# A change to a kernel

A Trainium2 kernel in Tile. Each change is traced through the code before it is run; then its result is given, and at the end why.

## The inputs

From the reference program:

~~~python
D_MODEL = 1024
BATCH = 1
SEQ = 1024
DEPTH = 1
D_PLE = 256
CONV_WIDTH = 4
NORM_EPS = 1e-6
RG_WIDTH = D_MODEL // 2
RG_BLOCKS = 8
RG_BLOCK = RG_WIDTH // RG_BLOCKS
RG_C = 8.0
GDN_HEADS = 8
GDN_DK = 128
GDN_DV = 128
GDN_KEY = GDN_HEADS * GDN_DK
GDN_VAL = GDN_HEADS * GDN_DV
GDN_CHUNK = 64
S5_WIDTH = D_MODEL // 2
S5_GROUP = 16
S5_GROUPS = S5_WIDTH // S5_GROUP
S5_STATE = 64
D_MIX = RG_WIDTH + GDN_VAL + S5_WIDTH
N_IN = 2 * RG_WIDTH + 2 * GDN_KEY + 2 * GDN_VAL + 2 * GDN_HEADS + 2 * S5_WIDTH
kernel_name = 'hymba_style_rglru_gdn_s5_hybrid'
_first_inputs = setup_inputs
_narrow_inputs = setup_inputs
~~~

The reference program's inputs, by name, type and shape:

~~~text
x: float32 [1, 1024, 1024]
p: float32 [1, 1, 1024, 256]
norm_g: float32 [1, 1024]
w_in: float32 [1, 1024, 6160]
rg_conv_w: float32 [1, 4, 512]
rg_conv_b: float32 [1, 512]
rg_w_a: float32 [1, 8, 64, 64]
rg_b_a: float32 [1, 512]
rg_w_x: float32 [1, 8, 64, 64]
rg_b_x: float32 [1, 512]
rg_lambda: float32 [1, 512]
gdn_conv_w: float32 [1, 4, 3072]
gdn_a_log: float32 [1, 8]
gdn_dt_bias: float32 [1, 8]
gdn_norm_g: float32 [1, 128]
s5_a_re: float32 [1, 32, 64]
s5_a_im: float32 [1, 32, 64]
s5_b_re: float32 [1, 32, 64, 16]
s5_b_im: float32 [1, 32, 64, 16]
s5_c_re: float32 [1, 32, 16, 64]
s5_c_im: float32 [1, 32, 16, 64]
s5_d: float32 [1, 512]
s5_log_dt: float32 [1, 32]
s5_w_glu: float32 [1, 512, 512]
s5_b_glu: float32 [1, 512]
w_out: float32 [1, 2048, 1024]
ple_norm_g: float32 [1, 1024]
ple_w_gate: float32 [1, 1024, 1024]
ple_w_proj: float32 [1, 256, 1024]
final_norm_g: float32 [1024]
~~~

## The kernel

This version passes the check below. Parts that the changes do not touch are left out, as marked.

~~~python
import math
from bisect import insort
from contextlib import ExitStack
from inspect import isgenerator
import numpy as np
import concourse.bacc as bacc
import concourse.bass as bass
import concourse.tile as tile
from concourse import bass_utils, mybir
F32 = mybir.dt.float32
F32R = mybir.dt.float32r
AF = mybir.ActivationFunctionType
ALU = mybir.AluOpType
PSUM = bass.MemoryType.PSUM
DMA = "dma"
# ... lines 16 to 18 left out
P = 128
S = 1024
# ... lines 21 to 24 left out
HEADS = 8
# ... lines 26 to 31 left out
SLOTS = dict(raw=2, cy=1, kT=4, dec=2, AT=3, qT=2, AQ=2, vn=2, sz=2, XT=2, kd=1, on=1, sA=1, sW=1)
class Task:
    def __init__(self, gen, lane, room, ready, prio, after):
        self.gen, self.lane, self.room, self.ready, self.prio, self.after, self.done = gen, lane, room, ready, prio, after, False
        self.name = gen.__name__
class Trunk:
# ... lines 38 to 42 left out
    def __init__(self, tc, ins, out):
        self.tc, self.nc, self.i, self.out = tc, tc.nc, ins, out
        self.tasks, self.count, self.last = [], 0, {}
# ... lines 46 to 52 left out
    def now(self):
        return self.free.get(PE, 0.0)
    def pin(self, ins):
        prev = self.last.get(ins.engine)
# ... lines 57 to 59 left out
        self.last[ins.engine] = ins.name
# ... lines 61 to 93 left out
    def shares_port(self, ins, e, outs):
        tens = [z for z in ins.ins if hasattr(z, "bass_ap") and not (len(z.ap) > 1 and all(m == 1 for _, m in z.ap[1:]) and z is not ins.ins[0])]
# ... lines 96 to 99 left out
    def account(self):
        code = self.nc.cur_bb.bb.instructions
        last = 0.0
        for ins in code[self.seen:]:
# ... lines 104 to 112 left out
            ready = 0.0
            for w, t, r in acc:
                m = self.mem.get(t.name)
                if m is None:
                    m = self.mem[t.name] = {}
                    if hasattr(t, "tag"):
                        old = self.tags.setdefault(t.tag, [])
                        b = t.tag_meta.bufs
                        if len(old) >= b:
                            ready = max(ready, sorted(max(self.mem[z].values(), default=0.0) for z in old)[-b])
# ... lines 123 to 128 left out
                for (u, ww, a0, a1, b0, b1), end in m.items():
                    if (w != ww or w and a1 > 1) and a0 < p1 and p0 < a1 and b0 < f1 and f0 < b1:
                        ready = max(ready, end + self.lag(u, unit))
            n = 1
            for _, z in outs[0].ap[1:]:
                n *= z
            port = e in self.port and self.shares_port(ins, e, outs)
            if unit == DMA:
                q0, q1 = self.queue.get(e, (-9.0, 0.0))
                start = max(q1, ready + 1.3, q0 + 0.47)
                end = start + max(0.06, n * outs[0].ap[0][1] * 4 / 359e3)
                self.queue[e] = start, end
            else:
                start = max(self.free.get(e, 0.0), ready)
# ... lines 143 to 147 left out
                if e == PE:
                    if start - self.now > 1.9:
# ... lines 150 to 162 left out
            last = max(last, end + (0.91 if unit == DMA else 0.25))
        self.seen = len(code)
        self.late = max(self.late, last)
        return last
# ... lines 167 to 175 left out
    def ps(self, pool, shape, reads=1):
        t = pool.tile(shape, F32, name=self.names[pool])
        self.open[t.name] = [pool, reads]
        return t
    def room(self, pool, n=1):
        return sum(p is pool for p, _ in self.open.values()) + n <= self.bufs[pool]
    def spawn(self, gen, lane, after=(), room=None, prio=None):
        t = Task(gen, lane, room, self.account(), self.PRIO.get(gen.__name__, 0) if prio is None else prio, tuple(after))
# ... lines 184 to 186 left out
    def step(self, t):
        self.account()
        self.late = 0.0
        for a in t.after:
            t.ready = max(t.ready, a.ready)
        t.after = ()
        try:
            y = next(t.gen)
            if isinstance(y, tuple):
                t.lane, t.room = y
            else:
                t.lane, t.room = y or t.lane, None
        except StopIteration:
            t.done = True
            self.tasks.remove(t)
        self.account()
        t.ready = max(t.ready, self.late)
    def when(self, t):
        if not all(a.done for a in t.after):
            return None
        if t.room is not None and not (t.room() if callable(t.room) else self.room(t.room)):
            return None
        ready = max([t.ready] + [a.ready for a in t.after])
        e = {"v": DVE, "a": ACT, "g": POOL}.get(t.lane)
        return ready if e is None else max(ready, self.free.get(e, 0.0) - self.AHEAD[math.ceil(t.prio) + 1])
    def tick(self):
        self.account()
        side, go = 1, True
        while go:
            go = False
            for t in list(self.tasks):
# ... lines 218 to 220 left out
                if w is not None and w <= self.now:
# ... lines 222 to 225 left out
    def wait(self, cond):
        while not cond():
            self.tick()
            if not cond():
                self.free[PE] = max(self.now, min(z for z in map(self.when, self.tasks) if z is not None))
    def need(self, *tasks):
        self.wait(lambda: all(t.done for t in tasks))
    def slot(self, tag, shape, name, dtype=F32):
        return self.wk.tile(shape, dtype, name=name, tag=tag, bufs=SLOTS[tag])
# ... lines 235 to 252 left out
    def rsqrt(self, pool, x, n, tag, bufs=2):
# ... lines 254 to 262 left out
        for _ in range(3):
# ... lines 264 to 274 left out
    def rstd_of(self, pool, ss, scale, eps, n, tag, bufs=2):
# ... lines 276 to 294 left out
    def norm_x(self, hpool, sp, startup, key):
# ... lines 296 to 314 left out
        sq = [self.slot(tag, [P, 2, 512], "xsq") for tag in ("cy", "kd")]
        tots = []
        def squares(half, sums):
            for k in range(KB):
                yield "a", lambda: there[half, k] <= self.now and all(t.done for t in tots[:-1])
# ... lines 320 to 327 left out
        def scale(half, sums):
            yield "pe", lambda: len(sums) == KB - 1 and all(t.done and t.ready <= self.now for t in sums) and self.room(self.psg)
            ss = self.ps(self.psg, [P, 4])
# ... lines 331 to 340 left out
            yield "pe", self.psg
            rb = self.ps(self.psg, [P, 512], KB)
# ... lines 343 to 356 left out
        for half in range(2):
            sums = []
            self.spawn(squares(half, sums), "a", room=lambda half=half: there[half, 0] <= self.now)
            self.spawn(scale(half, sums), "pe", room=lambda sums=sums: len(sums) == KB - 1)
# ... lines 361 to 374 left out
    def take(self, key):
        self.need(self.wtask[key])
# ... lines 377 to 383 left out
    def psum(self):
        self.need(*self.drains[-2:-1])
        return self.psp.tile([P, 512], F32, name="pp")
    def project(self, blk, evac, room=None, then=None):
        whi, wlo = self.take(blk)
        for half in range(2):
# ... lines 390 to 397 left out
            self.drains.append(self.spawn(self.drain(ps, evac, half), "a", self.drains[-1:], room))
            if then:
                then(half)
    def project_conv(self, blk, wconv, bias, act=None, after=()):
# ... lines 402 to 404 left out
        self.rawbusy.append(lambda: all(t.done for t in out))
        y = self.slot("cy", [P, S], "cy")
        busy, out = self.cybusy, []
        def conv(half):
            sl = slice(512 * half, 512 * half + 512)
            yield "a", lambda: all(t.done for t in busy)
# ... lines 411 to 417 left out
            if act:
                yield "a", lambda: all(t.done for t in after)
# ... lines 420 to 428 left out
    def gates(self, pool, keep):
# ... lines 430 to 444 left out
        bT = self.slot("kT", [32, S], "baT")
        for half in range(2):
            sl = slice(512 * half, 512 * half + 512)
            yield "pe", lambda: not self.hleft[half] and self.room(self.psa)
            ps = self.ps(self.psa, [32, 512])
# ... lines 450 to 457 left out
        ps = self.ps(self.psc, [P, NT, 32])
# ... lines 459 to 510 left out
        ps = self.ps(self.psc, [P, 2, 64], 3)
# ... lines 512 to 534 left out
        self.grow = self.dram.tile([HEADS, S], F32, name="grow")
# ... lines 536 to 553 left out
    def rg_setup(self, cp):
        nc = self.nc
        self.rcw = self.load(cp, "rg_conv_w", [P, 4, 4])
        self.rcb = self.load(cp, "rg_conv_b", [P, 4])
        self.least = cp.tile([P, 1], F32, name="least")
        nc.gpsimd.memset(self.least, 1e-30)
        self.rba = self.load(cp, "rg_b_a", [P, 4])
        self.rbx = self.load(cp, "rg_b_x", [P, 4])
# ... lines 562 to 570 left out
    def rg_tile(self, i, after):
        xr, raw, cv = self.project_conv(i, self.rcw[:, i, :], self.rcb[:, i:i + 1])
        box = []
        t = self.spawn(self.rg_post(i, xr, box), "pe", after=cv + after, room=self.psa)
# ... lines 575 to 580 left out
    def rg_post(self, i, xr, box):
# ... lines 582 to 585 left out
        for w in range(2):
            ps = []
            for half in range(2):
                yield "pe", self.psa
                ps.append(self.ps(self.psa, [P, 512]))
# ... lines 591 to 596 left out
        T = self.slot("sz", [P, S], "rT")
# ... lines 598 to 615 left out
        yield "v", lambda: box and box[0].done
# ... lines 617 to 652 left out
    def s5_base(self, keep, pool):
# ... lines 654 to 662 left out
        T = lambda n: small[:, next(free), :]
# ... lines 664 to 666 left out
        dt, _, _ = yield from self.exp_acc(T, ldt)
# ... lines 668 to 745 left out
        for _ in range(3):
# ... lines 747 to 777 left out
    def s5_tables(self, i, pool, tabs):
# ... lines 779 to 781 left out
        gs = slice(8 * i, 8 * i + 8)
        sh = [P, 8, 16]
        w = pool.tile([P, 7] + sh[1:], F32, name="s_w", bufs=1)
        for z, n in enumerate(("s5_b_re", "s5_b_im", "s5_c_re", "s5_c_im")):
            nc.sync.dma_start(out=w[:, z], in_=self.i[n][:, gs, :])
# ... lines 787 to 790 left out
        G = self.slot("kT", [P, 8, 8, 16], "s_G")
        kr, ki = (a[:, gs].unsqueeze(2).to_broadcast(sh) for a in self.s5k)
        Aq, Bq, Ag, Bg = (a[:, gs, :] for a in self.s5p)
# ... lines 794 to 811 left out
        part = self.spawn(part_g(), "v", room=lambda: i == 0 or i - 1 in self.shifted)
        yield
        yield from q
        QT = self.slot("kT", [P, 8, P], "s_QT")
# ... lines 816 to 850 left out
        for q in range(2):
            pool_ = (self.psc, self.pso)[q]
            yield "pe", lambda: part.done and part.ready <= self.now and self.room(pool_)
# ... lines 854 to 861 left out
        v.tensor_tensor(out=Kp[:, :, 0:16], in0=Kp[:, :, 0:16], in1=self.dd[:, gs, :], op=ALU.add)
        tabs.extend((QT, Kp, Gf, C, Sn, R8[:, gs]))
# ... lines 864 to 874 left out
    def s5_gate(self, i):
# ... lines 876 to 884 left out
        self.rawbusy.append(lambda: sv.done)
    def s5_post(self, i, uP, tabs):
# ... lines 887 to 893 left out
        U = self.slot("kd", sh, "s_U")
# ... lines 895 to 910 left out
        for q in range(2):
            yield "pe", lambda: self.room(self.psg) or self.room(self.psa)
            pt = self.ps(self.psg if self.room(self.psg) else self.psa, [P, 4, P], 2)
# ... lines 914 to 946 left out
        for q in range(2):
            yield "pe", lambda: shifted.done and (self.room(self.psg) or self.room(self.psa))
            pt = self.ps(self.psg if self.room(self.psg) else self.psa, [P, 4, P])
# ... lines 950 to 968 left out
    def gdn_setup(self, cp):
        self.gcw = self.load(cp, "gdn_conv_w", [P, 24, 4])
        self.gng = self.load(cp, "gdn_norm_g", [P, 1])
        nc = self.nc
        self.adiag = self.dram.tile([HEADS, 4, NT, 32, 32], F32, name="adiag")
        self.xdiag = self.dram.tile([HEADS, 4, NT, 32, 32], F32, name="xdiag")
        self.decs = 0
        self.hd = [dict() for _ in range(HEADS)]
    def load_dec(self, h):
        yield "d", lambda: self.decs < SLOTS["dec"]
        self.decs += 1
        dec = self.slot("dec", [P, NT, P], "dec")
        self.nc.sync.dma_start(out=dec, in_=self.dec[h].rearrange("p (t i) -> p t i", t=NT))
        return dec
    def k_proj(self, h):
        nc, d = self.nc, self.hd[h]
        kT = d["kT"] = self.slot("kT", [P, S], "kT")
        def act(y, raw, sl):
            nc.scalar.activation(out=kT[:, sl], in_=y[:, sl], func=AF.Silu)
            yield
        y, raw, cv = self.project_conv(16 + h, self.gcw[:, 8 + h, :], None, act, self.posts[:3] if h < 2 else self.posts)
        d["k"] = self.spawn(self.k_post(h, cv), "d", after=cv[:1] + [self.decays[h]] + ([self.hd[h - 3]["levels"]] if h >= 3 else []))
    def sums(self, src, cv):
        nc = self.nc
        ss = self.tiny.tile([P, NT], F32, name="ss", bufs=2)
        for q in range(2):
            yield "pe", lambda: cv[q].done and cv[q].ready <= self.now and self.room(self.psg)
            pt = self.ps(self.psg, [P, 4, P], 4)
            self.transpose4(src, q, pt)
            yield "a"
            for k in range(4):
                nc.scalar.activation(out=pt[:, k, :], in_=pt[:, k, :], func=AF.Square, accum_out=ss[:, 4 * q + k:4 * q + k + 1])
        yield "v"
        return ss
    def products(self, pt, a, b, q):
        for k in range(4):
            sl = slice((4 * q + k) * P, (4 * q + k + 1) * P)
            self.mm(out=pt[:, k, :], lhsT=a[:, sl], rhs=b[:, sl], start=True, stop=True)
    def k_post(self, h, cv):
        nc, d = self.nc, self.hd[h]
        kT = d["kT"]
        hs = slice(h * NT, (h + 1) * NT)
# ... lines 1011 to 1018 stand in the diff
            self.products(pt, kT, kT, q)
            yield "v"
            for k in range(4):
                t = 4 * q + k
                nc.vector.scalar_tensor_tensor(out=AT[:, t, :], in0=pt[:, k, :], scalar=1.0, in1=self.ident,
                                               op0=ALU.mult, op1=ALU.mult, accum_out=ss[:, t:t + 1])
                if k == 1:
                    yield
        nc.vector.tensor_scalar(out=ss, in0=ss, scalar1=EPS, scalar2=None, op0=ALU.add)
        r = yield from self.rsqrt(self.tiny, ss, NT, "kr")
        bp = d["bp"] = self.tiny.tile([P, NT], F32, name="bp", bufs=5)
        nc.vector.tensor_tensor(out=bp, in0=r, in1=r, op=ALU.mult)
        nc.vector.tensor_tensor(out=bp, in0=bp, in1=self.beta[:, hs], op=ALU.mult)
        sk = d["sk"] = self.tiny.tile([P, NT], F32, name="sk", bufs=5)
        nc.vector.tensor_tensor(out=sk, in0=ss, in1=r, op=ALU.mult)
        for q, pt in enumerate(pts):
            yield "v"
            for k in range(4):
                t = 4 * q + k
                nc.vector.scalar_tensor_tensor(out=AT[:, t, :], in0=pt[:, k, :], scalar=bp[:, t:t + 1],
                                               in1=dec[:, t, :], op0=ALU.mult, op1=ALU.mult)
                if k == 1:
                    yield
        self.decs -= 1
        yield "d"
        for b in range(4):
            bs = slice(32 * b, 32 * b + 32)
            nc.sync.dma_start(out=self.adiag[h, b].rearrange("t j i -> j t i"), in_=AT[bs, :, bs])
    def solve(self, h0):
        nc = self.nc
        A = self.slot("sA", [64, 32, 32], "sA")
        nc.sync.dma_start(out=A, in_=self.adiag[h0:h0 + 2].rearrange("h b t j i -> (h b t) j i"))
        W = self.slot("sW", [64, 32, 32], "sW")
        yield "g"
        nc.gpsimd.memset(W, 0.0)
        nc.gpsimd.affine_select(out=W, in_=W, compare_op=ALU.not_equal, fill=1.0, base=0,
                                pattern=[[1, 32], [-1, 32]], channel_multiplier=0)
        tmp = self.gp.tile([64, 256], F32, name="sT", bufs=1)
        e, lane = (nc.gpsimd, "g") if h0 >= SOLVE_G else (nc.vector, "v")
        yield lane
        for j in range(31):
# ... lines 1060 to 1068 left out
    def q_proj(self, h):
        nc, d = self.nc, self.hd[h]
# ... lines 1071 to 1074 left out
        y, raw, cv = self.project_conv(8 + h, self.gcw[:, h, :], None, act)
        d["q"] = self.spawn(self.q_post(h, cv), "d", after=cv[:1] + [d["k"]])
    def q_post(self, h, cv):
        nc, d = self.nc, self.hd[h]
        dec = yield from self.load_dec(h)
        ps = yield from self.sums(d["qT"], cv)
        cq = d["cq"] = self.tiny.tile([P, NT], F32, name="cq", bufs=3)
        nc.vector.tensor_scalar(out=cq, in0=ps, scalar1=EPS, scalar2=EPS * 128.0, op0=ALU.add, op1=ALU.mult)
        AQ = d["AQ"] = self.slot("AQ", [P, NT, P], "AQ")
        for q in range(2):
            yield "pe", self.psg
            pt = self.ps(self.psg, [P, 4, P])
            self.products(pt, d["kT"], d["qT"], q)
# ... lines 1088 to 1090 left out
    def v_proj(self, h):
        nc, d = self.nc, self.hd[h]
# ... lines 1093 to 1095 left out
        y, raw, cv = self.project_conv(24 + h, self.gcw[:, 16 + h, :], None, act)
        d["v"] = self.spawn(self.v_post(h, y), "pe", after=cv + [d["k"]], room=self.psg)
        self.cybusy = [d["v"]]
    def v_post(self, h, y):
        nc, d = self.nc, self.hd[h]
        vn = d["vn"] = self.slot("vn", [P, NT, P], "vn")
        for q in range(2):
            pt = self.ps(self.psg, [P, 4, P])
# ... lines 1104 to 1108 left out
            if q == 0:
                yield "pe", self.psg
    def z_proj(self, h):
        nc, d = self.nc, self.hd[h]
# ... lines 1113 to 1115 left out
    def levels(self, h):
        nc, gp, d = self.nc, self.gp, self.hd[h]
        a = nc.scalar
        AT = d["AT"]
        XT = d["XT"] = self.slot("XT", [P, NT, P], "XT")
# ... lines 1121 to 1132 left out
        yield "pe", self.psa
        ps = self.ps(self.psa, [P, NT, 32], 2)
# ... lines 1135 to 1142 left out
        yield "pe", self.psa
        ps = self.ps(self.psa, [P, NT, 32], 3)
# ... lines 1145 to 1153 left out
        yield "pe", self.psa
        ps = self.ps(self.psa, [P, NT, 64])
# ... lines 1156 to 1160 left out
        yield "pe", self.psa
        ps = self.ps(self.psa, [P, NT, 64])
# ... lines 1163 to 1166 left out
    def chain(self, h):
        nc, gp, d = self.nc, self.gp, self.hd[h]
        v, a = nc.vector, nc.scalar
        kT, qT, AQ, XT, vn, bp = (d[k] for k in ("kT", "qT", "AQ", "XT", "vn", "bp"))
        on = d["on"] = self.slot("on" if h % 2 else "kd", [P, NT, P], "on")
        so = d["so"] = gp.tile([P, NT], F32, name="so", bufs=2)
        Sm = None
        for t in range(NT):
# ... lines 1175 to 1177 left out
            if t:
                p1 = self.ps(self.psc, [P, P])
                self.mm(out=p1, lhsT=kT[:, sl], rhs=Sm, start=True, stop=True)
# ... lines 1181 to 1183 left out
            if t < NT - 1:
                pk = self.ps(self.psa, [P, P])
                self.tr(out=pk, in_=kT[:, sl], identity=self.ident)
# ... lines 1187 to 1193 left out
            if t < NT - 1:
                kd = gp.tile([P, P], F32, name="kd", bufs=2)
                a.activation(out=kd, in_=pk, func=AF.Copy, scale=self.ekd[:, hc:hc + 1])
# ... lines 1197 to 1203 left out
            if t < NT - 1:
                p3 = self.ps(self.psc, [P, P])
                self.mm(out=p3, lhsT=kd, rhs=V, start=True, stop=True)
# ... lines 1207 to 1216 left out
            yield "pe", lambda: self.room(self.psc) and self.room(self.pso) and self.room(self.psa)
    def chain_out(self, h, t, po, oi):
        nc, gp, d = self.nc, self.gp, self.hd[h]
# ... lines 1220 to 1228 left out
    def finish(self, h):
        nc, gp, d = self.nc, self.gp, self.hd[h]
# ... lines 1231 to 1237 left out
        for q in range(2):
# ... lines 1239 to 1242 left out
            yield "pe", self.psa
            pt = self.ps(self.psa, [P, 4, P])
# ... lines 1245 to 1249 left out
        nc.sync.dma_start(out=self.mix[4 + h], in_=sz)
    def gdn(self, zs):
        hd = self.hd
        for h in range(HEADS):
            d = hd[h]
            prev = [hd[h - 1]["chain"]] if h else []
            d["chain"] = self.spawn(self.chain(h), "pe", [d["levels"], d["q"], d["v"]] + prev,
                                    lambda: self.room(self.psc) and self.room(self.pso) and self.room(self.psa))
            d["fin"] = self.spawn(self.finish(h), "v", [d["chain"], d["z"]])
            if h + 3 < HEADS:
                self.need(*prev)
                self.k_proj(h + 3)
                if h % 2 == 0:
                    hd[h + 2]["solve"] = hd[h + 3]["solve"] = self.spawn(self.solve(h + 2), "d", [hd[h + 2]["k"], hd[h + 3]["k"]])
            if h + 1 < HEADS:
                n = hd[h + 1]
                n["levels"] = self.spawn(self.levels(h + 1), "g", [n["solve"], d["levels"]] + prev)
                self.need(*prev)
                self.q_proj(h + 1)
                self.v_proj(h + 1)
                self.need(*([hd[h - 1]["fin"]] if h else self.decays))
                if h == HEADS - 2:
                    prep = self.spawn(self.glu_prep(zs), "d")
                self.z_proj(h + 1)
        return prep
    def mm3(self, ps, pairs):
        n, last = 0, 3 * len(pairs) - 1
        for (ah, al), (bh, bl) in pairs:
            for l, r in ((ah, bh), (ah, bl), (al, bh)):
                self.fill(out=ps, lhsT=l, rhs=r, start=(n == 0), stop=(n == last))
                n += 1
    def glu_prep(self, zs):
        nc = self.nc
        for k, (ta, tb) in enumerate((("kT", "kT"), ("sA", "sW"), ("vn", "XT"), ("qT", "AQ"))):
            yield "d", lambda: self.decs < SLOTS["dec"] and (self.hd[7]["solve"], self.hd[6]["chain"])[k > 1].done
            self.decs += 1
            z = self.slot("dec", [P, S], "gz")
            nc.sync.dma_start(out=z, in_=self.zd[k])
            yield "a"
            hi, lo = self.slot(ta, [P, S], "gzh", F32R), self.slot(tb, [P, S], "gzl", F32R)
            nc.scalar.copy(out=hi, in_=z)
            yield "v"
# ... lines 1292 to 1298 stand in the diff
            nc.sync.dma_start(out=z, in_=self.zd[i])
            g = self.slot("sz", [P, S], "gg")
            nc.sync.dma_start(out=g, in_=self.sgd[i])
            yield "g"
            nc.gpsimd.tensor_tensor(out=g, in0=g, in1=z, op=ALU.mult)
            box.append(g)
        def glu_post(i, sig, box):
# ... lines 1306 to 1318 stand in the diff
                sl = slice(512 * half, 512 * half + 512)
                ps = self.psum()
                self.mm3(ps, [((wh[:, k, :], wl[:, k, :]), (zs[k][0][:, sl], zs[k][1][:, sl])) for k in range(4)])
                self.drains.append(self.spawn(self.drain(ps, lambda ps, half, sl, i=i, sig=sig: nc.scalar.activation(
                    out=sig[:, :, 4 * half:4 * half + 4].rearrange("p c j -> p j c"),
                    in_=ps.rearrange("p (j c) -> p j c", c=P), func=AF.Sigmoid, bias=bg[:, i:i + 1]), half), "a", self.drains[-1:]))
            t.append(self.spawn(glu_post(i, sig, box), "v", self.drains[-1:] + [pr]))
        return t
    def ple_proj(self):
        nc = self.nc
        self.ppd = self.dram.tile([S, D], F32, name="ppd")
        H = [slice(0, 512), slice(512, 1024)]
        raws, hl = {}, {}
        tags = iter((("vn", "vn"), ("XT", "XT"), ("sz", "sz"), ("on", "sA")))
        src = ("pT", "ple_w_proj")
        for n in range(2):
            for k in range(2):
                raws[n, k] = self.slot("kT", [P, S], "praw")
                a, b = next(tags)
                hl[n, k] = self.slot(a, [P, S], "ph", F32R), self.slot(b, [P, S], "pl", F32R)
        def part(half, n, k):
            r, (hi, lo) = raws[n, k][:, H[half]], (z[:, H[half]] for z in hl[n, k])
            nc.scalar.copy(out=hi, in_=r)
            e, lane = nc.vector, "v"
            yield lane
            e.tensor_tensor(out=lo, in0=r, in1=hi.bitcast(F32), op=ALU.subtract)
        parts = {}
        for half, n in ((0, 0), (0, 1), (1, 1), (1, 0)):
            for k in range(2):
                nc.sync.dma_start(out=raws[n, k][:, H[half]], in_=self.i[src[n]][k * P:(k + 1) * P, H[half]])
                parts[half, n, k] = self.spawn(part(half, n, k), "a")
            if (half, n) != (0, 0):
                yield
        def save(ps, t, nh, o):
            nc.scalar.copy(out=o[:, t % 2], in_=ps)
            if t % 2:
                yield "g"
                nc.gpsimd.dma_start(out=self.ppd[(t - 1) * P:(t + 1) * P, H[nh]].rearrange("(a p) c -> p a c", p=P), in_=o)
            yield
        yield
        n, banks = 0, (self.psp, self.psa, self.psc, self.psp, self.psa, self.pso)
        for g, nh in ((0, 0), (0, 1), (1, 0), (1, 1)):
            self.need(*(parts[z, m, k] for k in range(2) for z, m in ((g, 0), (nh, 1))))
            for t in range(4 * g, 4 * g + 4):
                tl = slice(t * P, (t + 1) * P)
                if t % 2 == 0:
                    self.need(*self.drains[-3:-2])
                    o = self.slot("AQ", [P, 2, 512], "po")
                pool = banks[n % len(banks)]
                self.need(*self.drains[-len(banks):1 - len(banks)])
                if pool is self.psp:
                    ps = self.psp.tile([P, 512], F32, name="pp")
                else:
                    self.wait(lambda: self.room(pool))
                    ps = self.ps(pool, [P, 512])
                self.mm3(ps, [((hl[0, k][0][:, tl], hl[0, k][1][:, tl]), (hl[1, k][0][:, H[nh]], hl[1, k][1][:, H[nh]]))
                              for k in range(2)])
                self.drains.append(self.spawn(save(ps, t, nh, o), "a", self.drains[-1:]))
                n += 1
    def wstream(self):
        nc = self.nc
        items = [("o", nh, k) for nh in range(2) for k in self.korder] + [("g", n2, k) for n2 in range(2) for k in range(KB)]
        for n, key in enumerate(items):
            yield "d", lambda: self.wused + 16 > n and n < len(self.ws) + 2
            w = self.i["w_out" if key[0] == "o" else "ple_w_gate"]
            raw = self.slot("raw", [P, 512], "wsr")
            nc.sync.dma_start(out=raw, in_=w[key[2] * P:(key[2] + 1) * P, 512 * key[1]:512 * key[1] + 512])
            hl = self.fr.tile([P, 2, 512], F32R, name="ws", bufs=16)
            self.spawn(self.split_late(raw, hl, key, self.ws, nc.gpsimd), "a")
    def split_late(self, raw, hl, key, store, e):
        nc = self.nc
        nc.scalar.copy(out=hl[:, 0, :], in_=raw)
        yield "v" if e is nc.vector else "g"
        e.tensor_tensor(out=hl[:, 1, :], in0=raw, in1=hl[:, 0, :].bitcast(F32), op=ALU.subtract)
        store[key] = hl
    def mstream(self):
        nc = self.nc
        n = 0
# ... lines 1397 to 1408 stand in the diff
    def out_proj(self):
        nc = self.nc
        self.h = [self.slot(t, [P, D], "h") for t in ("qT", "qT", "AQ", "AQ", "vn", "vn", "XT", "XT")]
        sets = [[(self.psp, "pp")] * 2 + [(self.psg, "pg")] * 2,
                [(self.psa, "pg")] * 2 + [(self.psc, "pc"), (self.pso, "po")]]
        def add(tt, sl, ps, nh):
            xt = self.slot("cy", [P, 512], "fx")
            nc.sync.dma_start(out=xt, in_=self.i["x"][tt * P:(tt + 1) * P, sl])
            yield "v"
            nc.vector.tensor_tensor(out=self.h[tt][:, sl], in0=ps, in1=xt, op=ALU.add)
            if nh == 1 and tt == 0:
                self.ple_gains()
            if nh == 1 and tt == 3:
                for z in range(2):
                    self.spawn_norm(z)
                    self.spawn_transpose(z)
        n, adds = 0, []
        for nh in range(2):
            sl = slice(512 * nh, 512 * nh + 512)
            for g in range(2):
                if n >= 2:
                    self.need(*adds[4 * n - 8:4 * n - 4])
                ps = [pool.tile([P, 512], F32, name=nm) for pool, nm in sets[n % 2]]
                n += 1
                for ki, k in enumerate(self.korder):
                    w = self.until(self.ws, ("o", nh, k))
                    m = self.until(self.ms, (nh, g, k))
                    for t in range(4):
                        tl = slice(t * P, (t + 1) * P)
                        for z, (a, b) in enumerate(((0, 0), (0, 1), (1, 0))):
                            self.fill(out=ps[t], lhsT=m[:, a, tl], rhs=w[:, b, :], start=(ki == 0 and z == 0),
                                      stop=(ki == 15 and z == 2))
                    self.mused += 1
                    self.wused += g
                for t in range(4):
                    adds.append(self.spawn(add(4 * g + t, sl, ps[t], nh), "d", adds[-1:]))
    def spawn_norm(self, t):
        self.norms[t] = self.spawn(self.ple_norm(t), "a")
    def spawn_transpose(self, t):
        self.spawn(self.ple_transpose(t), "pe", [self.norms[t]])
    def ple_norm(self, t):
        nc, sp = self.nc, self.tiny
        ht = self.h[t]
        hs = self.hs[t] = self.slot("sz", [P, D], "fhs")
        ss = sp.tile([P, 1], F32, name="fss", bufs=2)
        nc.scalar.activation(out=hs, in_=ht, func=AF.Square, accum_out=ss)
        yield "v"
        r = yield from self.rstd_of(sp, ss, 1.0 / D, EPS, 1, "fr")
        yield
        nc.vector.scalar_tensor_tensor(out=hs, in0=ht, scalar=r, in1=self.plg, op0=ALU.mult, op1=ALU.mult)
    def ple_transpose(self, t):
        ta, tb = ("kT", "kT") if t % 2 else ("sA", "sW")
        th = self.slot(ta, [P, KB, P], "fth", F32R)
        tlo = self.slot(tb, [P, KB, P], "ftl", F32R)
# ... lines 1463 to 1469 stand in the diff
        nc = self.nc
        self.plg = self.slot("kT", [P, D], "plg")
        nc.sync.dma_start(out=self.plg, in_=self.i["ple_norm_g"].partition_broadcast(P))
        self.fng = self.slot("kT", [P, D], "fng")
        nc.sync.dma_start(out=self.fng, in_=self.i["final_norm_g"].partition_broadcast(P))
    def ple(self, sp):
        nc = self.nc
        def fetch(t, box):
            pp = self.slot("dec", [P, D], "fpp")
            nc.sync.dma_start(out=pp, in_=self.ppd[t * P:(t + 1) * P, :])
            box.append(pp)
            yield
        def gated(t, gt, box, sl):
            e, lane = (nc.vector, "v") if t == NT - 1 else (nc.gpsimd, "g")
            yield lane
            e.tensor_tensor(out=gt[:, sl], in0=gt[:, sl], in1=box[0][0][:, sl], op=ALU.mult)
            yield
            e.tensor_tensor(out=self.h[t][:, sl], in0=self.h[t][:, sl], in1=gt[:, sl], op=ALU.add)
            yield "a"
            nc.scalar.activation(out=gt[:, sl], in_=self.h[t][:, sl], func=AF.Square,
                                 accum_out=box[1][:, sl.start // 512:sl.start // 512 + 1])
            if t == NT - 1:
                yield "v"
                nc.vector.tensor_tensor(out=box[0][0][:, sl], in0=self.h[t][:, sl], in1=self.fng[:, sl], op=ALU.mult)
        def post(t, ss2, box):
            ht = self.h[t]
            r2 = sp.tile([P, 1], F32, name="fs2", bufs=2)
            nc.vector.tensor_tensor(out=r2, in0=ss2[:, 0:1], in1=ss2[:, 1:2], op=ALU.add)
            r2 = yield from self.rstd_of(sp, r2, 1.0 / D, EPS, 1, "fr2")
            yield
            if t < NT - 1:
                nc.vector.scalar_tensor_tensor(out=ht, in0=ht, scalar=r2[:, 0:1], in1=self.fng, op0=ALU.mult, op1=ALU.mult)
            else:
                nc.vector.tensor_scalar(out=ht[:, :512], in0=box[0][:, :512], scalar1=r2[:, 0:1], scalar2=None, op0=ALU.mult)
                nc.scalar.activation(out=ht[:, 512:], in_=box[0][:, 512:], func=AF.Copy, scale=r2[:, 0:1])
            yield "d"
            for sl in ([slice(0, D)] if t < NT - 1 else [slice(0, 512), slice(512, D)]):
                nc.sync.dma_start(out=self.out[t * P:(t + 1) * P, sl], in_=ht[:, sl])
        posts = []
        for t in range(NT):
            box = []
            f = self.spawn(fetch(t, box), "d", posts[-2:-1])
# ... lines 1512 to 1515 left out
            if t >= 3:
                self.need(posts[t - 3])
            gt = self.slot("AT", [P, D], "fgt")
            ss2, parts = sp.tile([P, 2], F32, name="fss2", bufs=2), []
            for n2 in range(2):
                sl = slice(512 * n2, 512 * n2 + 512)
                wg = [self.until(self.ws, ("g", n2, k)) for k in range(KB)]
# ... lines 1523 to 1530 left out
        self.need(*posts)
    def build(self):
        tc, nc = self.tc, self.nc
        with ExitStack() as st:
            E = st.enter_context
            self.stack = st
            self.dram = E(tc.tile_pool(name="dram", bufs=1, space=DRAM))
            self.mix = self.dram.tile([16, P, S], F32, name="mix")
            cp = E(tc.tile_pool(name="const", bufs=1))
            self.tiny = cp
            self.wk = E(tc.tile_pool(name="wk", bufs=1))
            self.consts(cp)
            self.psp = E(tc.tile_pool(name="psp", bufs=2, space=PSUM))
            self.psg = E(tc.tile_pool(name="psg", bufs=2, space=PSUM))
            self.psa = E(tc.tile_pool(name="psa", bufs=2, space=PSUM))
            self.psc = E(tc.tile_pool(name="psc", bufs=1, space=PSUM))
            self.pso = E(tc.tile_pool(name="pso", bufs=1, space=PSUM))
            hst = ExitStack()
            self.wp = E(tc.tile_pool(name="wp", bufs=2, side="right"))
            hp = hst.enter_context(tc.tile_pool(name="hn", bufs=1, side="right"))
            self.names = {self.psp: "pp", self.psg: "pg", self.psa: "pg", self.psc: "pc", self.pso: "po"}
            self.bufs = {self.psp: 2, self.psg: 2, self.psa: 2, self.psc: 1, self.pso: 1}
            order = [dict(x=0, e=4, s=40, g=44)[z] + i for z, i in ORDER] + [16, 17, 18, 8, 24, 32]
            for h in range(HEADS - 1):
                order += ([19 + h] if h + 3 < HEADS else []) + [9 + h, 25 + h, 33 + h]
# ... lines 1556 to 1561 left out
            self.dec = self.dram.tile([HEADS, P, S], F32, name="dec")
            with ExitStack() as s5s:
                s5k = s5s.enter_context(tc.tile_pool(name="s5k", bufs=1))
                p1 = s5s.enter_context(tc.tile_pool(name="p1s", bufs=1))
                sbs = ExitStack()
                sb = sbs.enter_context(tc.tile_pool(name="s0", bufs=1))
# ... lines 1568 to 1570 left out
                self.norm_x(hp, cp, startup, order[0])
                g = self.spawn(self.gates(sb, cp), "d")
                pass
                tabs, tiles, outs, box, self.shifted = [[] for _ in range(4)], [], [], [], set()
                tables = [self.spawn(self.s5_tables(0, p1, tabs[0]), "d", [base])]
                for _ in startup:
                    pass
                self.rg_setup(cp)
                rg, dec = [g], []
                self.decays = dec
                for kind, i in ORDER:
                    if not box and (i == 1 and kind == OPEN or g.done and base.done):
                        self.need(g, base)
                        sbs.close()
                        box.append(s5s.enter_context(tc.tile_pool(name="s5y", bufs=1)))
                    if kind == "s":
                        self.need(*outs[:-1])
                        if i < 3:
                            tables.append(self.spawn(self.s5_tables(i + 1, p1, tabs[i + 1]), "d", tables[-1:] + tiles[-1:]))
                        tiles.append(self.s5_in(i, [tables[i]] + tiles[-1:], tabs[i], box, outs))
                    elif kind == "g":
                        self.s5_gate(i)
                    elif kind == "x":
                        last = rg[1:]
                        t, gate = self.rg_tile(i, rg)
                        rg = [g, t]
                    else:
                        self.need(*last)
                        self.rg_gate(i, gate)
                self.gdn_setup(cp)
                self.posts = tiles
                for h in range(HEADS):
                    dec.append(self.spawn(self.decay(h), "d", dec[-2:-1] + rg if h < 3 else dec[-2:],
                                          prio=self.PRIO["decay" if h < 3 else "decay_late"]))
                self.k_proj(0)
                self.k_proj(1)
                self.k_proj(2)
                self.need(*tiles, *outs)
            with tc.tile_pool(name="gdn", bufs=1) as self.gp:
                hd = self.hd
                bg = self.load(cp, "s5_b_glu", [P, 4])
                hd[0]["solve"] = hd[1]["solve"] = self.spawn(self.solve(0), "d", [hd[0]["k"], hd[1]["k"]])
                hd[0]["levels"] = self.spawn(self.levels(0), "g", [hd[0]["solve"]])
                self.q_proj(0)
                self.v_proj(0)
                self.z_proj(0)
                zs = []
                prep = self.gdn(zs)
                hst.close()
                self.fr = st.enter_context(tc.tile_pool(name="fr", bufs=1, side="right"))
                self.stream_setup()
# ... lines 1622 to 1630 stand in the diff
    o["x"] = np.asarray(x)[0]
    o["xT"] = o["x"].T
    o["norm_g"] = np.asarray(norm_g)[0].reshape(KB, P).T
    w = np.asarray(w_in)[0]
    big = np.concatenate([w[:, :5120], w[:, 5136:]], axis=1)
    o["w_blk"] = big.reshape(KB, P, 48, P).transpose(2, 1, 0, 3)
    o["w_ba"] = w[:, 5120:5136].reshape(KB, P, 16).transpose(1, 0, 2)
    o["rg_lambda"] = np.asarray(rg_lambda)[0].reshape(4, P).T
    o["gdn_a_log"] = np.asarray(gdn_a_log)[0]
    o["gdn_dt_bias"] = np.asarray(gdn_dt_bias)[0]
    o["rg_conv_w"] = a["rg_conv_w"][0].reshape(4, 4, P).transpose(2, 1, 0)
    for n in ("rg_conv_b", "rg_b_a", "rg_b_x"):
        o[n] = a[n][0].reshape(4, P).T
    for n in ("rg_w_a", "rg_w_x"):
        o[n] = a[n][0].reshape(4, 2, 64, 64)
    o["s5_d"] = a["s5_d"][0].reshape(32, 16).T
    dup = lambda z: np.concatenate([z, z], axis=0)
    o["s5_log_dt"] = a["s5_log_dt"][0]
    for n in ("s5_a_re", "s5_a_im"):
        o[n] = dup(a[n][0].T)
    for n in ("s5_b_re", "s5_b_im"):
        o[n] = dup(a[n][0].transpose(1, 0, 2))
    for n in ("s5_c_re", "s5_c_im"):
        o[n] = dup(a[n][0].transpose(2, 0, 1))
    o["gdn_conv_w"] = a["gdn_conv_w"][0].reshape(4, 24, P).transpose(2, 1, 0)
    o["gdn_norm_g"] = a["gdn_norm_g"][0].reshape(P, 1)
    o["s5_w_glu"] = a["s5_w_glu"][0].reshape(4, P, 4, P).transpose(2, 1, 0, 3)
    o["s5_b_glu"] = a["s5_b_glu"][0].reshape(4, P).T
    o["pT"] = a["p"][0, 0].T
    for n in ("w_out", "ple_norm_g", "ple_w_gate", "ple_w_proj"):
        o[n] = a[n][0]
    o["final_norm_g"] = a["final_norm_g"]
# ... lines 1663 to 1669 stand in the diff
        Trunk(tc, ins, out).build()
    nc.compile()
    return nc
def kernel(**inputs):
    a = layout(**inputs)
    nc = program({k: v.shape for k, v in a.items()})
    r = bass_utils.run_bass_kernel_spmd(nc, [{"in_" + k: v for k, v in a.items()}], core_ids=[0])
    return r.results[0]["out_y"].reshape(1, S, D)
~~~

## The check

Each version is built for the chip and then run in the instruction-level simulator with its race detector on. The run must end, and the outputs must be finite and agree with the reference within bounds. A version can fail by a data race, a semaphore race, a deadlock, NaN or inf, wrong values, a read of memory that it has not written, or a refusal by the build. The simulator fills memory that was never written with NaN and refuses most reads of bytes that still belong to an earlier tile. Tile gives a tile its slot at its first write; tiles of one tag take their slots in the order in which the code first writes them, while other ready work may be reordered; a deadlock over slots is found when the kernel is built.

## Change 1, to the kernel above

~~~diff
--- before.py
+++ after.py
@@ -1011,8 +1011,9 @@
         dec = yield from self.load_dec(h)
         ss = self.tiny.tile([P, NT], F32, name="kss", bufs=2)
         AT = d["AT"] = self.slot("AT", [P, NT, P], "AT")
-        yield "pe", lambda: cv[1].done and cv[1].ready <= self.now and self.room(self.psg, 2)
-        pts = [self.ps(self.psg, [P, 4, P], 8) for _ in range(2)]
+        yield "pe", lambda: cv[1].done and cv[1].ready <= self.now and (self.room(self.psg, 2) or h < 3 and self.room(self.psa, 2))
+        pool = self.psg if self.room(self.psg, 2) else self.psa
+        pts = [self.ps(pool, [P, 4, P], 8) for _ in range(2)]
         for q, pt in enumerate(pts):
             if q:
                 yield "pe"
@@ -1292,7 +1293,7 @@
             nc.vector.tensor_tensor(out=lo, in0=z, in1=hi.bitcast(F32), op=ALU.subtract)
             self.decs -= 1
             zs.append((hi, lo))
-    def glu(self, zs, bg):
+    def glu(self, zs, bg, gs):
         nc = self.nc
         def pre(i, box):
             z = self.slot("cy", [P, S], "gz")
@@ -1306,13 +1307,12 @@
             nc.vector.tensor_tensor(out=sig, in0=sig, in1=box[0].rearrange("p (j c) -> p c j", c=P), op=ALU.mult)
             yield "d"
             nc.sync.dma_start(out=self.mix[12 + i], in_=sig.rearrange("p c j -> p (c j)"))
-        t, last = [], self.hd[HEADS - 2]["fin"]
+        t, last = self.glt, self.hd[HEADS - 2]["fin"]
         for i in range(4):
             wh, wl = self.take(("g", i))
-            self.need(*t[-2:-1])
-            if i:
+            if i == 3:
                 self.need(last)
-            sig = self.slot("kd" if i % 2 else "kT", [P, P, 8], "gs")
+            sig = self.slot("kd", [P, P, 8], "gs") if i == 3 else gs.tile([P, P, 8], F32, name="gs", bufs=3)
             box = []
             pr = self.spawn(pre(i, box), "d", t[-1:] + [last])
             for half in range(2):
@@ -1397,12 +1397,18 @@
         for nh in range(2):
             for g in range(2):
                 for k in self.korder:
-                    yield "d", lambda: self.mused + 3 > n and n < len(self.ms) + 2 and (k != 4 + HEADS - 1 or self.hd[HEADS - 1]["fin"].done)
+                    yield "d", lambda: self.mused + 3 > n and n < len(self.ms) + 2 and self.mixed(k)
                     raw = self.slot("dec", [P, 512], "mr")
                     nc.sync.dma_start(out=raw, in_=self.mix[k, :, 512 * g:512 * g + 512])
                     m = self.slot("AT", [P, 2, 512], "mhl", F32R)
                     self.spawn(self.split_late(raw, m, (nh, g, k), self.ms, nc.vector), "a", prio=self.PRIO["split_soon"])
                     n += 1
+    def mixed(self, k):
+        if k < 4:
+            return True
+        if k < 4 + HEADS:
+            return self.hd[k - 4]["fin"].done
+        return len(self.glt) > k - 12 and self.glt[k - 12].done
     def until(self, store, key):
         self.wait(lambda: key in store)
         return store[key]
@@ -1463,7 +1469,7 @@
         yield from self.transpose_split(self.hs[t], th, tlo, self.psg)
         self.hT[t] = (th, tlo)
     def stream_setup(self):
-        self.ws, self.ms, self.wused, self.mused = {}, {}, 0, 0
+        self.ws, self.ms, self.wused, self.mused, self.glt = {}, {}, 0, 0, []
         self.norms, self.hT, self.hs = {}, {}, {}
         self.korder = list(range(3 + HEADS)) + [12, 13, 14, 15, 3 + HEADS]
     def ple_gains(self):
@@ -1622,9 +1628,10 @@
                 self.spawn(self.wstream(), "d", [prep])
                 self.spawn(self.mstream(), "d", [prep])
                 self.need(prep)
-                self.glu(zs, bg)
-                self.out_proj()
-                self.ple(cp)
+                with tc.tile_pool(name="gsig", bufs=1) as gs:
+                    self.glu(zs, bg, gs)
+                    self.out_proj()
+                    self.ple(cp)
 def layout(x, norm_g, w_in, rg_lambda, gdn_a_log, gdn_dt_bias, **kw):
     a = {k: np.asarray(v) for k, v in kw.items()}
     o = {}
@@ -1663,7 +1670,7 @@
     return {k: np.ascontiguousarray(v) for k, v in o.items()}
 _NC = None
 def program(shapes):
-    nc = bacc.Bacc("TRN2", target_bir_lowering=False, num_devices=1, dynamic_dma_scratch_size=8192)
+    nc = bacc.Bacc("TRN2", target_bir_lowering=False, num_devices=1, dynamic_dma_scratch_size=4096)
     ins = {n: nc.dram_tensor("in_" + n, s, F32, kind="ExternalInput").ap() for n, s in shapes.items()}
     out = nc.dram_tensor("out_y", (S, D), F32, kind="ExternalOutput").ap()
     with tile.TileContext(nc) as tc:
~~~

### Trace

1. The hunks in order.
 - `k_post`: the two product tiles (2 × one PSUM bank, 8 reads each) may come from `psa` when `psg` lacks two places, for h < 3.
 - `glu` signature and body: `t` becomes `self.glt`; `self.need(*t[-2:-1])` goes; `need(last)` moves from i ≥ 1 to i == 3; `sig` 0–2 come from the new pool `gs`, `sig` 3 from tag `kd`; `kT` is no longer used there.
 - `mstream`: the gate on k == 11 becomes `self.mixed(k)`.
 - `stream_setup`: makes `self.glt`.
 - `build`: pool `gsig` around `glu`, `out_proj`, `ple`.
 - `program`: DMA scratch 8192 → 4096.

2. `k_post`. Could `pool` be picked with only one free place? `when` evaluates the room, then `step` calls `account()` and `next`. `account` only records more reads, so places can only become free. The lambda held because `psg` had two, or because h < 3 and `psa` had two; the next line takes `psg` if it has two, else `psa`. For h ≥ 3 only the first arm exists, so `psa` is not reached. Closed by `self.room(self.psg, 2) or h < 3 and self.room(self.psa, 2)`.

3. Can those tiles starve somebody? `self.ps` enters both in `open` at once, so `room(self.psa)` is false for `rg_post`, `levels` and the rest until the reads are traced. Each tile gets four accumulating reads and four `bp` reads: 8, as declared. Between taking and the last read `k_post` yields only for lanes "pe", "v" and whatever `rsqrt` does on [P, 8] SBUF data; the printed part asks for no second PSUM place. With h < 3 there is no dependence on `levels`. A waiter therefore waits only for a holder that moves on. Both pools have full-bank tiles named "pg" through `self.names`, and VectorE reads one PSUM tensor per instruction, with `ident` or `dec` in SBUF. The Trainium skill's PSUM page allows VectorE at most one PSUM tensor input, which holds.

4. `glu` slots by hand.
 - i = 0: `sig` is `gs` slot 0, [128, 128, 8] fp32 = 4096 B per partition. `pr` waits for fin6. Two halves are projected; the drains write columns 0–3 and 4–7 of j, so all 1024 elements are written before `glu_post` reads.
 - i = 1, 2: slots 1, 2; three tiles on `bufs=3`, so no reuse and no wait on an untraced reader. This is why the removed `need(t[-2:-1])` is not missed for `sig`: previously tiles 0 and 2 shared `kT`, 1 and 3 shared `kd`.
 - i = 3: `kd`, one slot. Its previous holder is `on` of head 6 (h % 2 == 0 selects "kd"); head 7 uses "on". `self.need(last)` with fin6 runs before the tile is made, so every access of `on` 6 is traced. Closed.

5. The removed wait also held back `pre`. Can several `pre` tasks share `cy` (one slot) and `sz` (two)? `pr` is spawned after `t[-1:] + [last]`; at i = 2 that is glu_post(1). So pre(2) starts after post(1) is traced to its DMA, and gz/gg pairs appear one at a time. `sz` holds z7 and one gg; gg1 can take the place gg0 left. Closed by `t[-1:]`.

6. What now overlaps with `out_proj`? Formerly t[1] was finished before i = 3; now pre(0) through pre(3) may all be pending when `out_proj` starts. `add` takes "cy" with `xt = self.slot("cy", [P, 512], "fx")`. If such a tile were written between a gz load and the GpSimd multiply, the SP queue could stall behind a slot whose release sits behind later loads. When is the first `add` spawned? After the ki loop of nh = 0, g = 0, which calls `self.until(self.ms, (0, 0, k))` for every k, 12 to 15 included. Those entries come from `mstream`, which passes k = 15 only when `glt[3].done`. So all four posts are traced before the first "fx". The new gate closes this.

7. `mixed` by number. k = 0–3: True, as before. k = 4: `hd[0]["fin"]`; k = 10: `hd[6]`; k = 11: `hd[7]`, equal to the old test. k = 12: needs `len(glt) > 0` and `glt[0].done`; k = 15: `len > 3`. A task is done only after its last step, and that last step of `glu_post` issues `dma_start(out=self.mix[12 + i]...)`. Thus the read of `mix[k]` is traced after the write and Tile orders the two on the DRAM tile. No unwritten read.

8. Can the gate stall for ever? Main waits in `until` for (0, 0, 12). `mstream` waits for glt[0], which needs its drains and pr 0; pr 0 needs fin6, already demanded at i == 3. None of these waits on `mstream` or on main. At k = 11, last in `korder`, fin7 needs chain 7 on `psa`, `psc`, `pso`; set 0 of `out_proj` holds `psp` and `psg` only. Set 1 comes at n = 1, after k = 11 is consumed. While main waits, `tick` runs the tasks, so `min` has a candidate.

9. Slots of `out_proj` after `glu`. h tiles use qT, AQ, vn, XT; their first writes are in `add`, after fin7 and after every `glu` matmul reading `zs` was traced. plg and fng go to `kT`, now with fewer tenants: zs 0 and heads 6, 7, all past. The first `pp` tiles follow glu's last drains exactly as before; those drains wait only on each other and on `sig`, whose slot is free by step 4. Whether q_post(7) and v_post(7) left `psg` by then: chain(7) follows chain(6) and both tasks precede it in spawning, while fin6 is still required at i = 3. The earlier start leaves a slight timing doubt here, with no printed line showing a clash.

10. `self.glt` has two readers, `glu` and `mixed`. `stream_setup()` stands before the spawns, and `mixed` also tests the length. `gsig` opens above "gdn" on the left side and closes before it, so nesting is in order; `fr` stands on the right.

11. Space and scratch. `gsig` adds 12288 B per partition, and the scratch cut returns 4096 B. `gdn`, `const` and the tile sizes of `wp` are in left-out lines, so the total cannot be formed; the s5 pools, which needed room together with `hn`, are closed by then. The scratch cut touches GpSimd-issued DMAs. The visible one, in `save`, moves 256 runs of 2 KiB, 16 data pairs per engine if spread over 16. The Trainium skill's debugging page warns that too many descriptors for the carveout hang the Pool queue, but gives no count that 16 per engine would break. Nothing printed reaches it.

12. Weighing. No fault that is certain was found. The riskiest new access is the `mstream` read of `mix[12..15]` alongside unfinished `glu` posts, closed by `self.glt[k - 12].done`; the same line keeps "cy" from being shared in flight. What remains is space for 12 KiB and, less likely, the smaller scratch or a slot stall from the new overlap. The forecast is that the version will pass.

Verdict before the run: it passes the check (chance of passing: 80 in 100).

### Result

The version passed the check. It also gave the right result on a Trainium2 chip.

## Why change 1 passed

A near version produced NaN or inf:

~~~text
NonfiniteError: mix_57 has 65536 nan elements, 100%
~~~

From that version to this one:

~~~diff
--- before.py
+++ after.py
@@ -1308,5 +1308,5 @@
             yield "d"
             nc.sync.dma_start(out=self.mix[12 + i], in_=sig.rearrange("p c j -> p (c j)"))
-        t, last = [], self.hd[HEADS - 2]["fin"]
+        t, last = self.glt, self.hd[HEADS - 2]["fin"]
         for i in range(4):
             wh, wl = self.take(("g", i))
@@ -1398,5 +1398,5 @@
             for g in range(2):
                 for k in self.korder:
-                    yield "d", lambda: self.mused + 3 > n and n < len(self.ms) + 2 and (k != 4 + HEADS - 1 or self.hd[HEADS - 1]["fin"].done)
+                    yield "d", lambda: self.mused + 3 > n and n < len(self.ms) + 2 and self.mixed(k)
                     raw = self.slot("dec", [P, 512], "mr")
                     nc.sync.dma_start(out=raw, in_=self.mix[k, :, 512 * g:512 * g + 512])
@@ -1404,4 +1404,10 @@
                     self.spawn(self.split_late(raw, m, (nh, g, k), self.ms, nc.vector), "a", prio=self.PRIO["split_soon"])
                     n += 1
+    def mixed(self, k):
+        if k < 4:
+            return True
+        if k < 4 + HEADS:
+            return self.hd[k - 4]["fin"].done
+        return len(self.glt) > k - 12 and self.glt[k - 12].done
     def until(self, store, key):
         self.wait(lambda: key in store)
@@ -1464,5 +1470,5 @@
         self.hT[t] = (th, tlo)
     def stream_setup(self):
-        self.ws, self.ms, self.wused, self.mused = {}, {}, 0, 0
+        self.ws, self.ms, self.wused, self.mused, self.glt = {}, {}, 0, 0, []
         self.norms, self.hT, self.hs = {}, {}, {}
         self.korder = list(range(3 + HEADS)) + [12, 13, 14, 15, 3 + HEADS]
~~~

The weak place is the order in which `mstream` traces its reads of `mix[12]` to `mix[15]` against the writes in `glu_post`. By the code, a read that comes first in program order has no write to wait for.

`self.mused + 3 > n` allows only n = 0, 1, 2 before `out_proj`, so k = 0 to 2. The read of k = 12, at n = 11, can come once `mused` is 9. By then `gdn` has demanded the `fin` tasks of heads 0 to 5, and `if i == 3` that of head 6. The near version tested only k = 11 beyond that, so nothing there made k = 12 to 15 wait for `glu_post`.

Its message fits: 65536 is 128 × 512, exactly one slice `self.mix[k, :, 512 * g:512 * g + 512]`, all NaN, and the check fills unwritten memory with NaN. Which k was read is not named; likely one of 12 to 15.

In this version `mixed` returns `self.glt[k - 12].done` after the length test. `t` is that same list, and a task is done only after its last step, which issues the store to `self.mix[12 + i]`.

The earlier kernel's `need(t[-2:-1])` ended posts 0 and 1 before `out_proj`. For 2 and 3 no printed line did so; likely timing did.

The trace in hindsight. The forecast was right. Step 7 decided it: it tied each k to its task and the task to the traced store, and the near version's NaN confirms that this gate is needed. Step 6 rightly added that `cy` also rests on it. 

Step 11's open space total and scratch doubt, and step 9's timing doubt, are settled for this program by the pass and the chip run. Step 11 rested on left-out sizes, step 9 on a guess about overlap, and step 2's claim about `account` on partly left-out lines.

To carry over. When a change removes a wait that let a producer finish before a separate stream reads its DRAM tile, check for every index that the read is traced only after the task that writes it is done.
